# A change to a kernel

A Trainium2 kernel in raw Bass. Each change is traced through the code before it is run; then its result is given, and at the end why.

## The inputs

From the reference program:

~~~python
D_MODEL = 1024
BATCH = 1
SEQ = 512
DEPTH = 1
DEC_BATCH = 1
DEC_SEQ = 1024
PAST_LEN = 128
HEAD_DIM = 64
HQ_A = 8
HKV_A = 2
H_B = 8
D_MIX = (HQ_A + H_B) * HEAD_DIM
SPLITS = (HQ_A * HEAD_DIM,
          HQ_A * HEAD_DIM + HKV_A * HEAD_DIM,
          HQ_A * HEAD_DIM + 2 * HKV_A * HEAD_DIM,
          HQ_A * HEAD_DIM + 2 * HKV_A * HEAD_DIM + H_B * HEAD_DIM,
          HQ_A * HEAD_DIM + 2 * HKV_A * HEAD_DIM + 2 * H_B * HEAD_DIM)
D_IN = HQ_A * HEAD_DIM + 2 * HKV_A * HEAD_DIM + 3 * H_B * HEAD_DIM
WINDOW = 128
BLK = 128
ROPE_THETA = 500000.0
ROT_DIM = HEAD_DIM // 4
GRID_W = 64
NA_ROWS = 8
NA_COLS = 16
NA_QROWS = 2
N_COLBLK = GRID_W // NA_COLS
KEY_COLS = 2 * NA_COLS
N_EXPERTS = 16
CAP_FACTOR = 2
D_EXPERT = 2 * D_MODEL
RMS_EPS = 1e-6
NEG_INF = -1e30
kernel_name = "hymba_window_natten_ec_moe_encoder"
_drawn_inputs = setup_inputs
def setup_inputs(seed: int = 0) -> dict:
    key = jax.random.key(seed)
    ks = jax.random.split(key, 16)
    f32 = jnp.float32
    nrm = lambda k, shape, s: jax.random.normal(k, shape, f32) * s
    return {
        "x_prompt": nrm(ks[0], (BATCH, SEQ, D_MODEL), 1.0),
        "x_sample": nrm(ks[1], (DEC_BATCH, DEC_SEQ, D_MODEL), 1.0),
        "g_attn": 1.0 + nrm(ks[2], (DEPTH, D_MODEL), 0.01),
        "w_in": nrm(ks[3], (DEPTH, D_MODEL, D_IN), D_MODEL ** -0.5),
        "g_out_a": 1.0 + nrm(ks[4], (DEPTH, HQ_A * HEAD_DIM), 0.01),
        "g_out_b": 1.0 + nrm(ks[5], (DEPTH, H_B * HEAD_DIM), 0.01),
        "sink_a": nrm(ks[6], (DEPTH, HQ_A), 0.5),
        "rpb_b": nrm(ks[7], (DEPTH, H_B, 2 * NA_ROWS - 1, 2 * NA_COLS - 1), 0.1),
        "w_out": nrm(ks[8], (DEPTH, D_MIX, D_MODEL), D_MIX ** -0.5),
        "g_ffn": 1.0 + nrm(ks[9], (DEPTH, D_MODEL), 0.01),
        "w_router": nrm(ks[10], (DEPTH, D_MODEL, N_EXPERTS), D_MODEL ** -0.5),
        "w_gate": nrm(ks[11], (DEPTH, N_EXPERTS, D_MODEL, D_EXPERT), D_MODEL ** -0.5),
        "w_up": nrm(ks[12], (DEPTH, N_EXPERTS, D_MODEL, D_EXPERT), D_MODEL ** -0.5),
        "w_down": nrm(ks[13], (DEPTH, N_EXPERTS, D_EXPERT, D_MODEL), D_EXPERT ** -0.5),
        "g_final": 1.0 + nrm(ks[14], (D_MODEL,), 0.01),
    }
def setup_inputs(seed=0):
    import zlib
    import numpy as np
    out = dict(_drawn_inputs(seed))
    spreads = {}
    factors = {'g_attn': 3.62,
     'g_out_a': 7.271,
     'g_out_b': 17.638,
     'sink_a': 64.0,
     'g_ffn': 6.211,
     'g_final': 32.886}
    for name, (base, spread) in spreads.items():
        noise = np.random.default_rng([zlib.crc32(name.encode()), seed]).standard_normal(out[name].shape)
        drawn = base * np.exp(spread * noise) if base else spread * noise
        out[name] = __import__('jax').numpy.asarray(drawn.astype(out[name].dtype))
    for name, factor in factors.items():
        out[name] = (out[name] * factor).astype(out[name].dtype)
    return out
~~~

## The kernel

This version passes the check below. Parts that the changes do not touch are left out, as marked.

~~~python
import numpy as np
from contextlib import ExitStack
import concourse.bass as bass
from concourse import mybir
F32 = mybir.dt.float32
F32R = mybir.dt.float32r
BF16 = mybir.dt.bfloat16
U32 = mybir.dt.uint32
ACT = mybir.ActivationFunctionType
ALU = mybir.AluOpType
AX = mybir.AxisListType
P = 128
D = 1024
DT = D // P
S_TOK, P_TOK = 1024, 512
TOK = S_TOK + P_TOK
TILES = TOK // P
S_TILES = S_TOK // P
GROUP = 512
G_TILES = GROUP // P
GROUPS = TOK // GROUP
HD = 64
# ... lines 23 to 25 left out
QA, KA, VA, QB, KB = 4, 1, 1, 4, 4
# ... lines 27 to 31 left out
CHUNKS = TURNED + VB
# ... lines 33 to 37 left out
EXPERTS = 16
DF = 2048
FT = DF // P
S_CAP, P_CAP = 2 * S_TOK // EXPERTS, 2 * P_TOK // EXPERTS
CAP = S_CAP + P_CAP
SEGMENTS = 4
SEG_AT = 32
SEG_ROWS = SEG_AT * (SEGMENTS - 1) + EXPERTS
PROMPT_AT = 2 * SEG_AT
S_SEG, P_SEG = S_TOK // 2, P_TOK // 2
class Tokens:
    def __init__(self, sample, prompt):
        self.sample, self.prompt = sample, prompt
    def at(self, rows, chunk, first, n):
        if first < S_TOK:
            return self.sample[rows, chunk, first:first + n]
        return self.prompt[rows, chunk, first - S_TOK:first - S_TOK + n]
class Values:
    def __init__(self, sample, prompt):
        self.sample, self.prompt = sample, prompt
    def tiles(self, first, n):
        if first < S_TILES:
# ... lines 60 to 67 stand in the diff
    def __init__(self, ident, eps, band, sink, gain_out, ident_in, eps_set, later_in):
        self.ident, self.eps, self.band, self.sink, self.gain_out = ident, eps, band, sink, gain_out
        self.ident_in, self.eps_set, self.later_in = ident_in, eps_set, later_in
class Lead:
    FIRST_LO, HI = 6, 4
    def __init__(self, keep, lows, rows, sb, sem):
        late, v_rows = keep.w_late, keep.v.sample[:].rearrange("p t c -> p (t c)")
        self.w = [rows[:, j, :] for j in range(self.FIRST_LO)] + [v_rows, keep.k.sample[:, self.HI, :]]
        self.w_lo = [lows[:, j, :] for j in range(self.FIRST_LO)] + [late[:, self.HI + 1, :], late[:, self.HI, :]]
        self.w_hi = [late[:, j, :] for j in range(self.HI)]
        self.m_hi, self.m_lo = sb("ld_m_hi", [P, DT, P], F32R)[:], sb("ld_m_lo", [P, DT, P], F32R)[:]
        self.x2 = [keep.k.prompt[:, 2 * i:2 * i + 2, :].rearrange("p a c -> p (a c)") for i in range(2)]
        self.w_in = [sem(f"ld_w_in{i}") for i in range(DT)]
        self.hi_m, self.lo_m, self.hi_w, self.lo_w = (sem(f"ld_{n}") for n in ("hi_m", "lo_m", "hi_w", "lo_w"))
class Mixed:
    PARTS = 1 + 2
    def __init__(self, q):
        self.q = q
# ... lines 86 to 96 left out
def turn_rows(nc, banks, src, ident, turned):
# ... lines 98 to 101 left out
    for last in both_halves:
        last.then_inc(turned, 1)
class Route:
    def __init__(self, rows, best, at, lists, gates, index, steps):
        self.rows, self.best, self.at, self.lists, self.gates, self.index = rows, best, at, lists, gates, index
        self.steps = steps
def buffers(nc, ctx):
    def sb(name, shape, dt=F32):
        return ctx.enter_context(nc.sbuf_tensor(name, shape, dt))
    def ps(name, shape, dt=F32):
        return ctx.enter_context(nc.psum_tensor(name, shape, dt))
    def sem(name):
        return ctx.enter_context(nc.semaphore(name))
    return sb, ps, sem
# ... lines 116 to 122 left out
def inverse_root(dve, step, done, ss, rt, tmp, out, scale):
    mean, sq, corr = tmp
    dve.reciprocal(out, rt).then_inc(step, 1)
    dve.tensor_scalar(mean, ss, scale, EPS, ALU.mult, ALU.add).then_inc(step, 1)
    dve.wait_ge(step, done + 2)
    dve.tensor_tensor(sq, out, out, ALU.mult).then_inc(step, 1)
    dve.wait_ge(step, done + 3)
    dve.tensor_tensor(corr, sq, mean, ALU.mult).then_inc(step, 1)
    dve.wait_ge(step, done + 4)
    dve.tensor_scalar(sq, corr, -0.5, 1.5, ALU.mult, ALU.add).then_inc(step, 1)
    dve.wait_ge(step, done + 5)
    dve.tensor_tensor(out, out, sq, ALU.mult).then_inc(step, 1)
    dve.wait_ge(step, done + 6)
WAITING = [60, 40, 8]
SQUARED_AT = [2, 5, 8, 11]
# ... lines 138 to 144 stand in the diff
        W_SLOTS, AHEAD, OUTS, PAIR = 3, 2, 4, 2
        xr = sb("pj_xr", [P, DT, GROUP])
        rs_wide = sb("pj_rs_wide", [P, G_TILES, P])
        junk = rs_wide[:].rearrange("p t c -> p (t c)").bitcast(BF16)
        gain = sb("pj_gain", [P, DT])
        ident, eps = shared.ident, shared.eps
# ... lines 151 to 164 left out
        turned = sb("pj_turned", [P, GROUP])
# ... lines 166 to 170 left out
        eps_set = shared.eps_set
# ... lines 172 to 177 left out
        widened, turned_back, spread_out = (sem(f"pj_{n}") for n in ("widened", "turned_back", "spread_out"))
# ... lines 179 to 189 left out
        near_taken = sem("pj_near_taken")
        block = ctx.enter_context(nc.Block())
        N = GROUPS * CHUNKS
        RAWS = ROTATED + VA
        SCALED = TURNED - RAWS
# ... lines 195 to 202 stand in the diff
            return (G_TILES + 1) * (g + 1)
        def rs_turned_with(g):
            return 2 * g + 1
        def v_turned_with(g):
            return 2 * g + 2
        def rows(t):
            return keep.q.sample[:, QA + t, :] if t < G_TILES else spare
# ... lines 210 to 212 left out
        @block.sync
        def _(sp):
# ... lines 215 to 231 left out
            def store_near(g):
                for k, t in enumerate(LAST_ORDER):
                    sp.wait_ge(near_taken, g * G_TILES + k + 1)
                    sp.dma_start(d["v"][g * G_TILES + t], near[:, t, :]).then_inc(keep.near_stored, 16)
# ... lines 236 to 243 left out
            sp.dma_start(keep.q.sample[:, QA:QA + G_TILES, :], d["x"][0].rearrange("t p e -> p t e")).then_inc(x_in, 16)
            load_tables(0)
            sp.dma_start(ident[:], d["ident"]).then_inc(shared.ident_in, 16)
            sp.dma_start(shared.band[:], d["band"]).then_inc(shared.later_in, 16)
            sp.dma_start(shared.sink[:], d["sink"]).then_inc(shared.later_in, 16)
            sp.dma_start(shared.gain_out[:], d["g_out"]).then_inc(shared.later_in, 16)
            for i in range(N):
                g, n = divmod(i, CHUNKS)
                following, _n = next_group(i)
                if i + W_SLOTS < N:
# ... lines 254 to 259 left out
                    if n == ROTATED + 3:
                        load_tables(following)
                if n == 3 and g:
                    store_near(g - 1)
            store_near(GROUPS - 1)
# ... lines 265 to 271 stand in the diff
                act.wait_ge(w_in[i % W_SLOTS], 16 * (i // W_SLOTS + 1))
                if i >= W_SLOTS:
                    act.wait_ge(chunk_done, i - W_SLOTS + 1)
                act.activation(w_hi[:, i % W_SLOTS, :, :].rearrange("p j c -> p (j c)"),
                               w[:, i % W_SLOTS, :], ACT.Copy).then_inc(hi_w, 1)
# ... lines 277 to 283 left out
            def take_root(g):
                tiles = slice(g * G_TILES, (g + 1) * G_TILES)
                act.wait_ge(squared, root_with(g) - 1)
                act.activation(rt[:, tiles], ss[:, tiles], ACT.Sqrt, bias=eps[:, 0:1],
                               scale=1.0 / D).then_inc(squared, 1)
# ... lines 289 to 294 left out
            act.wait_ge(eps_set, 1)
# ... lines 296 to 309 left out
            for i in range(N + 1):
                if 0 < i:
# ... lines 312 to 318 left out
                    elif q == CHUNKS - 1:
                        if g:
                            act.wait_ge(keep.near_stored, 16 * G_TILES * g)
# ... lines 322 to 341 left out
        def _(dve):
# ... lines 343 to 348 left out
            def invert(g):
                tiles = slice(g * G_TILES, (g + 1) * G_TILES)
# ... lines 351 to 355 left out
                dve.tensor_copy(rs_wide[:], rs[:, tiles].unsqueeze(2).broadcast_to([P, G_TILES, P])).then_inc(widened, 1)
            def spread(g):
# ... lines 358 to 361 left out
                dve.tensor_tensor(cos[:], cos[:], rs_row[:], ALU.mult).then_inc(spread_out, 1)
                dve.tensor_tensor(sin[:], sin[:], rs_row[:], ALU.mult).then_inc(spread_out, 1)
# ... lines 364 to 369 left out
            def rotate(g, q):
# ... lines 371 to 373 left out
                dve.stream_shuffle(turned[:], mine, TURN).then_inc(rotated, 1)
                dve.wait_ge(rotated, 3 * r + 1)
                dve.tensor_tensor(turned[:], turned[:], sin[:], ALU.mult).then_inc(rotated, 1)
                dve.tensor_tensor(mine, mine, cos[:], ALU.mult).then_inc(rotated, 1)
# ... lines 378 to 380 left out
                dve.tensor_tensor(dst, mine, turned[:], ALU.add).then_inc(again_done, 1)
                dve.wait_ge(again_done, r + 1)
            def scale_out(g, q):
                t0, src = g * GROUP, out_of(g, q)[:]
                dve.wait_ge(chunk_done, g * CHUNKS + q + 1)
                if q < FIRST_KB:
                    dst = keep.q.at(slice(0, P), QA + q - FIRST_QB, t0, GROUP)
                    dve.tensor_tensor(dst.rearrange("p (s r c) -> p r s c", s=STRIPS, r=Q_ROWS),
                                      src.rearrange("p (r s c) -> p r s c", s=STRIPS, r=Q_ROWS),
                                      rs_row[:].rearrange("p (r s c) -> p r s c", s=STRIPS, r=Q_ROWS),
                                      ALU.mult).then_inc(scaled, 1)
                else:
                    dve.scalar_tensor_tensor(out=keep.k.at(slice(0, P), KA + q - FIRST_KB, t0, GROUP), in0=src,
                                             scalar=SCALE, in1=rs_row[:], op0=ALU.mult,
                                             op1=ALU.mult).then_inc(scaled, 1)
# ... lines 396 to 403 left out
            for i in range(N + 2):
# ... lines 405 to 417 left out
                if q == ROTATED and g < GROUPS:
                    tiles = slice(g * G_TILES, (g + 1) * G_TILES)
                    dve.wait_ge(turned_back, v_turned_with(g))
                    dve.tensor_tensor(keep.v.tiles(g * G_TILES, G_TILES), v_ps[:].rearrange("p (t c) -> p t c", t=G_TILES),
                                      rs[:, tiles].unsqueeze(2).broadcast_to([P, G_TILES, P]), ALU.mult).then_inc(v_copied, 1)
# ... lines 423 to 429 left out
        def _(pe):
# ... lines 431 to 438 left out
            def turn_roots(g):
                pe.wait_ge(widened, g + 1)
# ... lines 441 to 445 left out
            pe.wait_ge(eps_set, 2)
            for _ in range(WAITING[0]):
                nc.tensor.matmul(near_ps[G_TILES - 1][:, 0:2 * P], blank[:, 0:P], blank, start=True, stop=True)
            for i in range(N + 1):
                g, n = divmod(i, CHUNKS)
                if i < N:
# ... lines 452 to 479 left out
                    if n == TURNED_AT[g]:
                        if g == 0:
                            pe.wait_ge(shared.ident_in, 16)
                        turn_roots(g)
                g, q = divmod(i - 1, CHUNKS)
                if q == ROTATED:
                    pe.wait_ge(taken, g * RAWS + RAWS)
                    if g:
                        pe.wait_ge(v_copied, g)
                        pe.wait_ge(near_taken, g * G_TILES)
                    for t in range(G_TILES):
                        c = slice(t * P, (t + 1) * P)
# ... lines 492 to 498 stand in the diff
KEY_COL = [0, 8, 24, 40]
STRIP_COLS = [24, K_COLS, K_COLS, 24]
BIAS_STRIPS = [0, 1, 3]
NEAR_KEYS = 12 * K_COLS
V_ROWS = P // K_COLS
NEAR_ROWS = [(0, 0, 12), (8, 4, 12), (0, 0, 8)]
GRID_H = [16, 16, 8]
V_TILES = [(0, V_ROWS * i) for i in range(4)] + [(S_TOK, V_ROWS * i) for i in range(2)]
class Window:
    def __init__(self, tile, first_key, keys, mask_at):
        self.window = True
        self.tile, self.first_key, self.keys, self.mask_at = tile, first_key, keys, mask_at
        self.tiles, self.tile_keys = keys // P, P
class Near:
    def __init__(self, number, kind, strip):
        self.window = False
        self.number, self.kind, self.strip = number, kind, strip
        self.group = 0 if kind < 2 else S_TOK
        self.q_row, self.k_row, self.rows = NEAR_ROWS[kind]
        self.cols = STRIP_COLS[strip]
        self.keys = self.rows * self.cols
        self.tiles, self.tile_keys = self.rows // V_ROWS, V_ROWS * self.cols
        self.v_tiles = [V_TILES.index((self.group, self.k_row + V_ROWS * i)) for i in range(self.tiles)]
def attention_blocks():
    window = []
    for first, tiles in ((0, S_TILES), (S_TILES, TILES - S_TILES)):
# ... lines 525 to 531 left out
def attend(nc, d, keep, shared, lead):
    ctx = ExitStack()
    with ctx:
        sb, ps, sem = buffers(nc, ctx)
        blocks = attention_blocks()
        units = [(b, pair, bi) for bi, b in enumerate(blocks) for pair in range(PAIRS)]
        N = len(units)
        sample = [bi for bi, b in enumerate(blocks) if (b.first_key < S_TILES if b.window else b.kind < 2)]
        SAMPLE_DONE = sample[-1]
        WINDOWS_DONE = [bi for bi in sample if blocks[bi].window][-1]
# ... lines 542 to 554 stand in the diff
        score = [ps(f"at_score{i}", [P, 512]) for i in range(SCORES)]
# ... lines 556 to 562 stand in the diff
            if b.window:
# ... lines 564 to 582 stand in the diff
        weighed = sem("at_weighed")
        kept = sem("at_kept")
        block = ctx.enter_context(nc.Block())
        @block.sync
        def _(sp):
            def load_bias(n):
                b = blocks[near_start[n] // PAIRS]
                slot, strip = n % BIASES, BIAS_STRIPS.index(1 if b.strip == 2 else b.strip)
                sp.dma_start(bias[:, slot, :, 0:b.keys],
                             d["near_bias"][b.kind, strip][:, :, 0:b.keys]).then_inc(bias_in[slot], 16)
            def load_values(n):
                strip, i = divmod(n, len(V_TILES))
                first = V_TILES[i][0] // GRID_W + V_TILES[i][1]
                cols = STRIP_COLS[strip]
                rows = d["v_grid"][first:first + V_ROWS, KEY_COL[strip]:KEY_COL[strip] + cols, :]
                sp.dma_start(v_near[0:V_ROWS * cols, n % V_SLOTS, :], rows).then_inc(v_in[strip % 2], 16)
            load_bias(0)
            sp.wait_ge(keep.near_stored, 16 * TILES)
            for n in range(len(V_TILES)):
                load_values(n)
            for n in range(1, BIASES):
                load_bias(n)
            values = len(V_TILES)
            for step in range(len(blocks) + 2):
                if step < len(blocks):
                    b = blocks[step]
                    if not b.window and b.number + BIASES < len(near_start):
                        sp.wait_ge(added, 2 * PAIRS * (step + 1))
                        load_bias(b.number + BIASES)
                bi = step - 2
                if bi < 0:
                    continue
                sp.wait_ge(kept, PAIRS * (bi + 1))
                done = len(V_TILES) * sum(x.kind == 2 for x in blocks[:bi + 1] if not x.window)
                for n in range(values, min(values + 2, V_SLOTS + done, len(V_TILES) * STRIPS)):
                    load_values(n)
                    values = n + 1
                if LOADING <= bi < LOADING + DT - 1:
                    j = bi - LOADING
# ... lines 622 to 635 stand in the diff
                act.wait_ge(lead.w_in[j], 16)
                act.activation(lead.w_hi[j], lead.w[j], ACT.Copy,
                               scale=shared.gain_out[:, j:j + 1]).then_inc(lead.hi_w, 1)
            for u in range(STEPS):
# ... lines 640 to 647 stand in the diff
                    if u >= PROBS // 2:
                        act.wait_ge(flipped_ps, 2 * (u - PROBS // 2) + 2)
                    pair, n = units[u][1], b.keys + b.window
                    for h in range(2):
                        act.wait_ge(added, 2 * u + h + 1)
                        act.activation(probs[:, (2 * u + h) % PROBS, 0:n],
                                       raw[:, 2 * pair + h, NEAR_KEYS - b.keys:NEAR_KEYS - b.keys + n],
                                       ACT.Exp, bias=neg_top[:, r, h:h + 1], scale=-1.0,
                                       accum_out=sums[:, r, h:h + 1]).then_inc(exped, 1)
                if u == N - 1:
                    act.wait_ge(kept, PAIRS * (FIRST_TILES + 1))
                    for dst, src in mixed.parts(0, lead.m_hi):
                        act.activation(dst, src, ACT.Copy).then_inc(lead.hi_m, 1)
                if N <= u < N + LEAD_SPLITS:
                    split(u - N)
        @block.vector
        def _(dve):
            dve.wait_ge(shared.later_in, 48)
            dve.tensor_scalar(neg_sink[:], sink[:], -1.0, None, ALU.mult).then_inc(negated, 1)
            dve.wait_ge(negated, 1)
# ... lines 668 to 673 stand in the diff
                    if not b.window and pair == 0:
                        dve.wait_ge(bias_in[b.number % BIASES], 16 * (b.number // BIASES + 1))
                    for h in range(2):
                        dve.wait_ge(scored, 2 * u + h + 1)
                        if b.window:
                            add = band[:, b.mask_at:b.mask_at + b.keys]
                            above = neg_sink[:, 2 * pair + h:2 * pair + h + 1]
                        else:
                            add = bias[:, b.number % BIASES, 2 * pair + h, 0:b.keys]
                            above = 3.0e38
                        dve.tensor_tensor_reduce(out=raw[:, 2 * pair + h, NEAR_KEYS - b.keys:NEAR_KEYS],
# ... lines 685 to 704 stand in the diff
                        dve.tensor_tensor(dst, src, hi.bitcast(F32), ALU.subtract).then_inc(lead.lo_m, 1)
                if N <= u < N + LEAD_SPLITS:
                    j = u - N
                    dve.wait_ge(lead.hi_w, j + 1)
                    dve.scalar_tensor_tensor(out=lead.w_lo[j], in0=lead.w[j], scalar=shared.gain_out[:, j:j + 1],
                                             in1=lead.w_hi[j].bitcast(F32), op0=ALU.mult,
                                             op1=ALU.subtract).then_inc(lead.lo_w, 1)
        @block.tensor
        def _(pe):
            def fill(n):
                both = ident[:].bitcast(BF16)
                for _ in range(n):
                    nc.tensor.matmul(score[2][:, 0:2 * P], both[:, 0:P], both, start=True, stop=True)
            for u in range(STEPS):
                if u < N:
                    b, pair, bi = units[u]
                    for h in range(2):
                        if 2 * u + h >= SCORES:
                            pe.wait_ge(added, 2 * u + h - SCORES + 1)
                        rows = slice(h * HD, (h + 1) * HD)
                        q = queries(u, rows)
                        if b.window:
                            k = keep.k.at(rows, 0, b.first_key * P, b.keys)
                        else:
                            k_rows = keep.k.at(rows, KA + pair, b.group + b.k_row * GRID_W, b.rows * GRID_W)
                            k = k_rows.rearrange("p (r c) -> p r c", c=GRID_W)[:, :, KEY_COL[b.strip]:KEY_COL[b.strip] + b.cols]
                        nc.tensor.matmul(score[(2 * u + h) % SCORES][:, 0:b.keys], q, k, start=True, stop=True).then_inc(scored, 1)
                if 0 <= u - FLIP < N:
                    v = u - FLIP
                    tiles, span = units[v][0].tiles, units[v][0].tile_keys
                    for i in range(2):
# ... lines 736 to 747 stand in the diff
                    if 0 <= v < N:
                        b, pair, bi = units[v]
                        if not b.window and pair == 0:
                            pe.wait_ge(v_in[b.strip % 2], 16 * len(V_TILES) * (b.strip // 2 + 1))
                        if v >= 2:
                            pe.wait_ge(kept, v - 1)
                        for h in range(2):
                            pe.wait_ge(copied[h], v + 1)
                        tiles, span = b.tiles, b.tile_keys
                        for i in range(tiles):
                            for h in range(2):
                                if b.window:
                                    values = keep.v.tiles(b.first_key + i, 1)[:, 0, h * HD:(h + 1) * HD]
                                else:
# ... lines 762 to 768 stand in the diff
                    pe.wait_ge(added, 2 * N)
                if u >= N:
                    fill(3 if u < STEPS - 1 else 8)
S_ROUNDS, P_ROUNDS = S_CAP // 8, P_CAP // 8
EARLY_ROUNDS = {S_TILES + 1: (1, 1, 1), S_TILES + 2: (1, 1, 1), S_TILES + 3: (1, 1, 1), S_TILES + 4: (1, 1, 0)}
# ... lines 774 to 776 left out
SAMPLE_ROWS, ALL_ROWS, PROMPT_ROWS = (
    (slice(0, SEG_AT + EXPERTS), S_SEG), (slice(0, SEG_ROWS), S_SEG), (slice(PROMPT_AT, SEG_ROWS), P_SEG))
# ... lines 779 to 796 left out
def mix(nc, d, keep, route, shared, lead):
    ctx = ExitStack()
    with ctx:
        sb, ps, sem = buffers(nc, ctx)
# ... lines 801 to 808 left out
        gain_out, ident, eps = shared.gain_out, shared.ident, shared.eps
# ... lines 810 to 846 left out
        topped, exped, inverted, aff_made = (sem(f"mx_{n}") for n in ("topped", "exped", "inverted", "aff_made"))
# ... lines 848 to 850 left out
        block = ctx.enter_context(nc.Block())
# ... lines 852 to 859 left out
        def _(sp):
            for t in range(2):
                sp.dma_start(x[t], d["x_tiles"][t]).then_inc(x_in[t], 16)
            sp.dma_start(gain_ffn[:], d["g_ffn"]).then_inc(late_in, 16)
            sp.dma_start(w_router[:], d["w_router"]).then_inc(late_in, 16)
            sp.dma_start(gain_router[:], d["g_router"]).then_inc(late_in, 16)
            sp.dma_start(gather_parts[:], d["gather_parts"]).then_inc(late_in, 16)
            for t in range(TILES):
                if t + 2 < TILES:
                    sp.wait_ge(summed, summed_with(t, A))
                    sp.dma_start(x[t % 2], d["x_tiles"][t + 2]).then_inc(x_in[t % 2], 16)
                sp.wait_ge(summed, summed_with(t, B))
                sp.dma_start(d["acc_tiles"][t], x2[t % 2]).then_inc(x2_out[t % 2], 16)
                sp.wait_ge(normed2, t + 1)
                sp.dma_start(d["h_tiles"][t], h[t % 2]).then_inc(h_out[t % 2], 16)
            for i in range(2):
                sp.wait_ge(x2_out[i], 16 * TILES // 2)
                sp.wait_ge(h_out[i], 16 * TILES // 2)
        @block.gpsimd
        def _(pool):
            pool.memset(ones[:], 1.0).then_inc(ready, 1)
            pool.memset(route.rows[:], -2.0).then_inc(ready, 1)
            pool.memset(route.best[:], 0.0).then_inc(ready, 1)
            pool.memset(route.lists[:], 0.0).then_inc(ready, 1)
            for t in range(TILES):
                own = squares[:, t % 2, :, :].rearrange("p (l j) c -> p l j c", l=2)
                pool.wait_ge(mixed_squared, Mixed.PARTS * (t + 1))
                pool.tensor_tensor(own[:, :, 0:2, :], own[:, :, 0:2, :], own[:, :, 2:4, :], ALU.add).then_inc(paired, 1)
                pool.wait_ge(paired, t + 1)
                if t >= 2 * PAIR:
                    pool.wait_ge(tallied, (t - 2 * PAIR) // PAIR + 1)
                pool.tensor_tensor(partial[:, t % (2 * PAIR), :, :], own[:, :, 0, :], own[:, :, 1, :],
                                   ALU.add).then_inc(folded, 1)
        LAST = TILES - 1
        @block.scalar
        def _(act):
            def take_root2(t):
                act.wait_ge(squared, t + 1)
                act.activation(rt2[:], ss2[:], ACT.Sqrt, bias=eps[:], scale=1.0 / D).then_inc(root2, 1)
# ... lines 899 to 931 left out
            for s in range(1, TILES + 1):
# ... lines 933 to 952 left out
                act.activation(e_aff[:], bank[6][:, LOGITS], ACT.Exp, bias=neg_top[:], scale=rs2[:],
                               accum_out=e_sum[:]).then_inc(exped, 1)
# ... lines 955 to 963 left out
        def _(dve):
# ... lines 965 to 982 left out
            def scale_h(t):
                if t >= 2:
                    dve.wait_ge(h_out[t % 2], 16 * (t // 2))
                dve.scalar_tensor_tensor(out=h[t % 2], in0=x2[t % 2], scalar=rs2[:],
                                         in1=gain_ffn[:], op0=ALU.mult, op1=ALU.mult).then_inc(normed2, 1)
# ... lines 988 to 991 left out
            def add(t, part):
# ... lines 993 to 998 left out
                for k in range(2):
# ... lines 1000 to 1003 left out
                    dve.scalar_tensor_tensor(out=x2[t % 2][:, c], in0=bank_of(t, part, k)[:],
                                             scalar=rs1[:, i % 2, col:col + 1],
                                             in1=(x if part == A else x2)[t % 2][:, c],
                                             op0=ALU.mult, op1=ALU.add).then_inc(summed, 1)
# ... lines 1008 to 1052 left out
        def _(pe):
            def project(s, part, pieces):
                for k, j in pieces:
                    if s == 0:
                        pe.wait_ge(lo_w, j + 1)
                    c = slice(k * HALF, (k + 1) * HALF)
                    last = three_pass(nc, bank_of(s, part, k)[:], (m_hi[s % 2][:, j, :], m_lo[s % 2][:, j, :]),
                                      (w_hi[j][:, c], w_lo[j][:, c]), j % 4 == 0, j % 4 == 3)
                    if j % 4 == 3:
                        last.then_inc(projected, 1)
# ... lines 1063 to 1124 left out
class Choice:
    def __init__(self, sem, second, mine, span, halves, upper, bank):
        self.halves, self.upper = halves, upper
        self.listed, self.turned, self.taken = sem("ch_listed"), sem("ch_turned"), sem("ch_taken")
        self.compared, self.moved, self.done = sem("ch_compared"), sem("ch_moved"), sem("ch_done")
        self.prepared = sem("ch_prepared")
        self.second, self.mine, self.span, self.bank = second, mine, span, bank
# ... lines 1132 to 1153 left out
def choose(dve, route, ch):
# ... lines 1155 to 1160 left out
    turned = ch.bank[:, 0:2 * SEG_ROWS].rearrange("p (l s e) -> p l s e", l=2, e=EXPERTS)
# ... lines 1162 to 1191 left out
FIN_BATCHES = [slice(0, 6), slice(6, 9), slice(9, 12)]
FIN_LOAD, FIN_STORE = 9, 19
FIN_SQUARES = [5, 6, 7, 8, 9, 10, 13, 14, 16, 17, 18, 20]
FIN_ROOTS = [11, 16, 20]
FIN_NORMS = [12, 13, 14, 15, 16, 17, 17, 18, 18, 20, 20, 20]
FIN_LAST = [4, 5]
def experts(nc, d, route, shared):
    ctx = ExitStack()
    with ctx:
        sb, ps, sem = buffers(nc, ctx)
# ... lines 1202 to 1205 left out
        ident, eps = shared.ident, shared.eps
# ... lines 1207 to 1260 left out
        eps_set = sem("fi_eps_set")
# ... lines 1262 to 1268 left out
        block = ctx.enter_context(nc.Block())
# ... lines 1270 to 1280 left out
        def _(sp):
            sp.dma_start(gain[:], d["g_final"]).then_inc(const_in, 16)
            def load_w(e, c):
                sp.wait_ge(lo_w, e * W_CHUNKS + c + 1)
                if c == SLOTS:
                    sp.wait_ge(gathered_s, (e + 1) * 16)
                    sp.wait_ge(gathered_p, (e + 1) * 16)
                sp.dma_start(w[:, c % SLOTS, :], d["w_experts"][e, c]).then_inc(w_in[c % SLOTS], 16)
            def load_fin(t):
                if t >= FIN_SLOTS:
                    sp.wait_ge(fin_moved[t % FIN_SLOTS], stored_at(t - FIN_SLOTS))
                sp.dma_start(fin[:, t % FIN_SLOTS, :], d["acc_tiles"][t]).then_inc(fin_moved[t % FIN_SLOTS], 16)
            def store_fin(t):
                sp.wait_ge(normed, t + 1)
                sp.dma_start(d["out_tiles"][t], fin[:, t % FIN_SLOTS, :]).then_inc(fin_moved[t % FIN_SLOTS], 16)
            with sp.Fori(0, LAST) as e:
                for c in range(W_CHUNKS):
                    load_w(e, c)
            for c in range(W_CHUNKS):
                load_w(LAST, c)
                if c == FIN_LOAD:
                    sp.wait_ge(y_free, LAST + START)
                if 0 <= c - FIN_LOAD < FIN_SLOTS // 2:
                    load_fin(2 * (c - FIN_LOAD))
                    load_fin(2 * (c - FIN_LOAD) + 1)
                if c >= FIN_STORE:
                    store_fin(c - FIN_STORE)
                    if c - FIN_STORE >= 2:
                        load_fin(c - FIN_STORE - 2 + FIN_SLOTS)
            for t in range(W_CHUNKS - FIN_STORE, TILES):
                store_fin(t)
                if t - 2 + FIN_SLOTS < TILES:
                    load_fin(t - 2 + FIN_SLOTS)
        @block.gpsimd
        def _(pool):
# ... lines 1316 to 1388 left out
        P_LOW, S_LOW = CAP, CAP + P_CAP
# ... lines 1390 to 1393 left out
        X_ROWS = [slice(i * P_CAP, (i + 1) * P_CAP) for i in range(FILLS)]
# ... lines 1395 to 1405 left out
        def _(act):
# ... lines 1407 to 1409 left out
            def high_x(turns, i):
                src, hi, _ = x_parts(i)
# ... lines 1412 to 1481 left out
            def finish_squares(c):
# ... lines 1483 to 1488 left out
                if c in FIN_ROOTS:
                    tiles = FIN_BATCHES[FIN_ROOTS.index(c)]
# ... lines 1491 to 1498 left out
        def _(dve):
# ... lines 1500 to 1515 left out
            def expert(e, last=False):
                spans, halves = e * SPANS, e * HALVES
                for c in range(W_CHUNKS + 1):
# ... lines 1519 to 1522 left out
                    if up_of(c) is not None:
# ... lines 1524 to 1529 left out
                        dve.tensor_tensor(hid[:], up_sum[:], silu[:], ALU.mult).then_inc(hidden, 1)
# ... lines 1531 to 1541 left out
                    elif last and c == W_CHUNKS:
# ... lines 1543 to 1545 left out
                        dve.tensor_tensor(last_s[:, WIDE:D], y_s[:, WIDE:D], gain[:, WIDE:D], ALU.mult).then_inc(gained, 1)
                        invert_last(0)
                        dve.wait_ge(gained, 2 * HALVES)
                        dve.tensor_scalar(last_s, last_s, last_rs[:, 0:1], None, ALU.mult).then_inc(rooted, 1)
                    elif c in DOWN_STEP:
# ... lines 1551 to 1558 left out
                        dve.tensor_scalar(y_p[:, k * WIDE:(k + 1) * WIDE], y_p_sum[:], gate_p[:, 0:1], None,
                                          ALU.mult).then_inc(p_scaled, 1)
# ... lines 1561 to 1573 left out
            def add_p(k):
                c, n = slice(k * WIDE, (k + 1) * WIDE), LAST * HALVES + k + 1
                if k == 0:
                    dve.wait_ge(y_free, LAST + START)
                    dve.wait_ge(rows_in, 32)
                    dve.wait_ge(eps_set, 1)
                dve.wait_ge(chunk_done, LAST * W_CHUNKS + (P_LAST if k else DOWN_STEP[0]) + START)
                dve.scalar_tensor_tensor(out=y_p_sum[:], in0=y_ps[k][1][0:P_CAP, :], scalar=last_gate_p, in1=x_p[0:P_CAP, c],
                                         op0=ALU.mult, op1=ALU.add).then_inc(y_summed, 1)
                dve.wait_ge(y_summed, n + START)
                dve.wait_ge(y_lowered, n)
                dve.scalar_tensor_tensor(out=y_p[:, c], in0=y_low[:], scalar=last_gate_p, in1=y_p_sum[:],
                                         op0=ALU.mult, op1=ALU.add).then_inc(added_p, 1)
            def add_s(k):
                c = slice(k * WIDE, (k + 1) * WIDE)
                dve.wait_ge(chunk_done, LAST * W_CHUNKS + DOWN_STEP[k] + START)
                dve.scalar_tensor_tensor(out=y_s[:, c], in0=y_ps[k][0], scalar=last_gate_s, in1=x_s[:, c],
                                         op0=ALU.mult, op1=ALU.add).then_inc(added_s, 1)
# ... lines 1592 to 1599 left out
            def finish_norms(c):
                if c in FIN_ROOTS:
                    b = FIN_ROOTS.index(c)
                    tiles = FIN_BATCHES[b]
# ... lines 1604 to 1608 left out
                for t in range(TILES):
                    if FIN_NORMS[t] == c:
                        x = fin[:, t % FIN_SLOTS, :]
                        dve.scalar_tensor_tensor(out=x, in0=x, scalar=rs[:, t:t + 1], in1=gain[:], op0=ALU.mult,
                                                 op1=ALU.mult).then_inc(normed, 1)
# ... lines 1614 to 1617 left out
        def _(pe):
            def turn_x(src, banks):
                for j in range(banks[0].shape[-1] // P_CAP):
                    c = slice(j * P_CAP, (j + 1) * P_CAP)
                    turned = [nc.tensor.transpose(banks[i][:, c], src[X_ROWS[i], j * P:(j + 1) * P],
# ... lines 1623 to 1629 left out
            def fill(n):
                both = ident[:].bitcast(BF16)
# ... lines 1632 to 1640 left out
            def expert(e, last=False):
# ... lines 1642 to 1652 left out
                def multiply_down(c, out, first_row, sample=True, prompt=True):
                    slot = c % SLOTS
                    for r in range(ROWS4):
                        n = first_row + r
                        hi, lo = (x[:, slot, r * WIDE:(r + 1) * WIDE] for x in (w_hi, w_lo))
                        s_hi, both, s_lo = ht[:, n, 0:S_CAP], ht[:, n, S_CAP:S_LOW], ht[:, n, S_LOW:2 * CAP]
# ... lines 1659 to 1706 left out
def program(nc, d):
# ... lines 1708 to 1716 left out
    with ExitStack() as outer:
        sb, _, sem = buffers(nc, outer)
# ... lines 1719 to 1727 left out
        ident, eps = sb("ident", [P, P]), sb("eps", [P, 1])
        with ExitStack() as middle:
            sb, _, _ = buffers(nc, middle)
            shared = Shared(
                ident, eps, sb("band", [P, WINDOW_KEYS]), sb("sink", [P, 2 * PAIRS]), sb("gain_out", [P, DT]),
                *(sem(n) for n in ("ident_in", "eps_set", "later_in")))
            with ExitStack() as later:
                later_sb, _, _ = buffers(nc, later)
                w_late = later_sb("ld_w_late", [P, KA + KB + 1, S_TOK], F32R)
            k_s = sb("k_s", [P, KA + KB, S_TOK])
            v_s = sb("v_s", [P, S_TILES, P])
            q_s = sb("q_s", [P, QA + QB, S_TOK])
            with ExitStack() as early:
                early_sb, _, _ = buffers(nc, early)
                x1_hi = early_sb("x1_hi", [P, DT, GROUP], F32R)
# ... lines 1743 to 1752 stand in the diff
            lead = Lead(keep, lows, sb("ld_w", [P, Lead.FIRST_LO, D]), sb, sem)
            attend(nc, d, keep, shared, lead)
            mix(nc, d, keep, route, shared, lead)
        experts(nc, d, route, shared)
def columns():
    qa0, ka0, va0 = 0, 512, 640
    qb0, kb0, vb0 = 768, 1280, 1792
    span = lambda a, n=P: list(range(a, a + n))
    out = [span(qa0 + HD * c, HD) + span(qa0 + HD * (c + 4), HD) for c in range(QA)]
    out += [span(ka0), span(va0)]
    out += [span(qb0 + P * c) for c in range(QB)] + [span(kb0 + P * c) for c in range(KB)]
    return np.array(out), np.array(span(vb0, NEAR_WIDTH))
def near_positions(kind, strip):
    q0, k0, _ = NEAR_ROWS[kind]
# ... lines 1767 to 1788 left out
def layouts(i):
# ... lines 1790 to 1794 left out
    turned, near = columns()
# ... lines 1796 to 1841 left out
~~~

## The check

Each version is built for the chip and then run in the instruction-level simulator with its race detector on. The run must end, and the outputs must be finite and agree with the reference within bounds. A version can fail by a data race, a semaphore race, a deadlock, NaN or inf, wrong values, a read of memory that it has not written, or a refusal by the build. The simulator fills memory that was never written with NaN and refuses most reads of bytes that still belong to an earlier tile.

## Change 1, to the kernel above

~~~diff
--- before.py
+++ after.py
@@ -60,8 +60,8 @@
             return self.sample[:, first:first + n, :]
         return self.prompt[:, first - S_TILES:first - S_TILES + n, :]
 class Heads:
-    def __init__(self, q, k, v, flipped, x1_hi, x1_lo, w_late, near_stored):
-        self.q, self.k, self.v, self.flipped = q, k, v, flipped
+    def __init__(self, q, k, v, x1_hi, x1_lo, w_late, near_stored):
+        self.q, self.k, self.v = q, k, v
         self.x1_hi, self.x1_lo, self.w_late = x1_hi, x1_lo, w_late
         self.near_stored = near_stored
 class Shared:
@@ -138,7 +138,7 @@
 ROOTED_AT, REFINED_AT = 12, 13
 SPLIT_AT = [6 + j for j in range(DT)]
 TURNED_AT = [2, 0, 0]
-def project(nc, d, keep, shared):
+def project(nc, d, keep, shared, spares):
     ctx = ExitStack()
     with ctx:
         sb, ps, sem = buffers(nc, ctx)
@@ -195,8 +195,7 @@
         LAST_ORDER = [1, 0, 2, 3]
         def out_of(g, n):
             return out_ps[(g * TURNED + n) % OUTS]
-        flat = keep.flipped[:].rearrange("p f k -> p (f k)")
-        spare, blank = flat[:, D:2 * D], flat[:, 0:P].bitcast(BF16)
+        spare, blank = spares[:, 1, :], spares[:, 0, 0:P].bitcast(BF16)
         def squared_with(t):
             return t + t // G_TILES + 1
         def root_with(g):
@@ -265,7 +264,7 @@
         @block.gpsimd
         def _(pool):
             pool.memset(eps[:], EPS).then_inc(eps_set, 1)
-            pool.memset(flat[:, 0:P], 0.0).then_inc(eps_set, 1)
+            pool.memset(spares[:, 0, 0:P], 0.0).then_inc(eps_set, 1)
         @block.scalar
         def _(act):
             def split(i):
@@ -492,7 +491,8 @@
                         last = nc.tensor.transpose(v_ps[:, c], raw[:, ROTATED % 2, c], ident[:])
                     last.then_inc(turned_back, 1)
 WINDOW_KEYS = 3 * P
-FLIPS = 6
+FLIPS = 3
+BLOCKS_FLIPPED = 7
 PAIRS = 4
 LEAD_SPLITS = 4
 STRIPS, Q_ROWS, Q_COLS, K_COLS = 4, 8, 16, 32
@@ -542,13 +542,13 @@
         FIRST_TILES = [bi for bi, b in enumerate(blocks) if not b.window and b.kind == 0][-1]
         LOADING = WINDOWS_DONE
         near_start = {b.number: PAIRS * bi for bi, b in enumerate(blocks) if not b.window}
-        PROBS, STATS, BIASES, V_SLOTS, SCORES = 8, 8, 2, 2 * len(V_TILES), 4
+        PROBS, STATS, BIASES, V_SLOTS, SCORES = 4, 8, 2, 2 * len(V_TILES), 4
         bias = sb("at_bias", [P, BIASES, 2 * PAIRS, NEAR_KEYS])
         ident, band, sink = shared.ident, shared.band, shared.sink
         neg_sink = sb("at_neg_sink", [P, 2 * PAIRS])
         raw = sb("at_raw", [P, 2 * PAIRS, NEAR_KEYS + 1])
         probs = sb("at_probs", [P, PROBS, NEAR_KEYS + 1])
-        flipped = keep.flipped
+        flipped = sb("at_flipped", [P, FLIPS, BLOCKS_FLIPPED, P])
         mixed = Mixed(keep.q)
         neg_top, sums, rden = (sb(f"at_{n}", [P, STATS, 2]) for n in ("neg_top", "sums", "rden"))
         v_near = sb("at_v_near", [P, V_SLOTS, PAIRS * P])
@@ -556,7 +556,7 @@
         flip_ps = [ps(f"at_flip{i}", [P, 512]) for i in range(2)]
         mixed_ps = [ps(f"at_mixed{i}", [P, 512]) for i in range(2)]
         ROWS = [slice(i * HD, (i + 1) * HD) for i in range(2)]
-        INVERT, FLIP, WEIGH, OUT = 1, 2, 3, 4
+        FLIP, WEIGH, OUT = 2, 3, 4
         STEPS = N + OUT + 1
         def queries(v, rows):
             b, pair, _ = units[v]
@@ -564,19 +564,16 @@
                 return keep.q.at(rows, pair, b.tile * P, P)
             return keep.q.at(rows, QA + pair, b.kind * GROUP + b.strip * P, P)
         def flip_to(v, i):
-            tiles = units[v][0].tiles
-            both = flipped[0:units[v][0].tile_keys, 2 * v % FLIPS:2 * v % FLIPS + 2, 0:tiles * P]
-            return both.rearrange("p h (c q) -> p h c q", q=P)[:, :, :, i * HD:(i + 1) * HD]
+            return flipped[:, v % FLIPS, 0:2 * units[v][0].tiles + 1, i * HD:(i + 1) * HD]
         def flip_from(v, i):
-            tiles = units[v][0].tiles
-            return flip_ps[i][0:units[v][0].tile_keys, 0:2 * tiles * HD].rearrange("p (h c q) -> p h c q", h=2, q=HD)
+            blocks = 2 * units[v][0].tiles + 1
+            return flip_ps[i][:, 0:blocks * HD].rearrange("p (b q) -> p b q", q=HD)
         bias_in = [sem(f"at_bias_in{i}") for i in range(BIASES)]
         negated = sem("at_negated")
         scored = sem("at_scored")
         added = sem("at_added")
         exped = sem("at_exped")
         inverted = sem("at_inverted")
-        shared_out = sem("at_shared_out")
         flipped_ps = sem("at_flipped_ps")
         copied = [sem("at_copied_act"), sem("at_copied_dve")]
         v_in = [sem(f"at_v_in{i}") for i in range(2)]
@@ -622,14 +619,6 @@
                     sp.dma_start(lead.w[j], d["w_out"][j]).then_inc(lead.w_in[j], 16)
                 if bi == SAMPLE_DONE:
                     sp.dma_start(lead.w[DT - 1], d["w_out"][DT - 1]).then_inc(lead.w_in[DT - 1], 16)
-        @block.gpsimd
-        def _(pool):
-            for v in range(N):
-                b, r = units[v][0], v % STATS
-                pool.wait_ge(inverted, v + 1)
-                for h in range(2):
-                    p = probs[:, (2 * v + h) % PROBS, 0:b.keys]
-                    pool.tensor_scalar(p, p, rden[:, r, h:h + 1], None, ALU.mult).then_inc(shared_out, 1)
         @block.scalar
         def _(act):
             def split(j):
@@ -640,8 +629,8 @@
                 if 0 <= u - FLIP < N:
                     v = u - FLIP
                     act.wait_ge(flipped_ps, 2 * v + 1)
-                    if 2 * v >= FLIPS:
-                        act.wait_ge(weighed, v - FLIPS // 2 + 1)
+                    if v >= FLIPS:
+                        act.wait_ge(kept, v - FLIPS + 1)
                     act.activation(flip_to(v, 0), flip_from(v, 0), ACT.Copy).then_inc(copied[0], 1)
                 if u < N:
                     b, r = units[u][0], u % STATS
@@ -668,6 +657,10 @@
             dve.tensor_copy(raw[:, :, NEAR_KEYS:], neg_sink[:].unsqueeze(2)).then_inc(negated, 1)
             dve.wait_ge(negated, 2)
             for u in range(STEPS):
+                if 0 <= u - FLIP < N:
+                    v, r = u - FLIP, (u - FLIP) % STATS
+                    dve.wait_ge(exped, 2 * v + 2)
+                    dve.reciprocal(rden[:, r, :], sums[:, r, :]).then_inc(inverted, 1)
                 if u < N:
                     b, pair, bi = units[u]
                     r = u % STATS
@@ -685,20 +678,17 @@
                                                  in0=score[(2 * u + h) % SCORES][:, 0:b.keys], in1=add, scale=-1.0, scalar=above,
                                                  op0=ALU.add, op1=ALU.min,
                                                  accum_out=neg_top[:, r, h:h + 1]).then_inc(added, 1)
-                if 0 <= u - INVERT < N:
-                    v, r = u - INVERT, (u - INVERT) % STATS
-                    dve.wait_ge(exped, 2 * v + 2)
-                    dve.reciprocal(rden[:, r, :], sums[:, r, :]).then_inc(inverted, 1)
                 if 0 <= u - FLIP < N:
                     v = u - FLIP
                     dve.wait_ge(flipped_ps, 2 * v + 2)
-                    if 2 * v >= FLIPS:
-                        dve.wait_ge(weighed, v - FLIPS // 2 + 1)
+                    if v >= FLIPS:
+                        dve.wait_ge(kept, v - FLIPS + 1)
                     dve.tensor_copy(flip_to(v, 1), flip_from(v, 1)).then_inc(copied[1], 1)
                 if 0 <= u - OUT < N:
                     v = u - OUT
                     dve.wait_ge(weighed, v + 1)
-                    dve.tensor_copy(queries(v, slice(0, P)), mixed_ps[v % 2][:, 0:P]).then_inc(kept, 1)
+                    dve.tensor_tensor(queries(v, slice(0, P)), mixed_ps[v % 2][:, 0:P],
+                                      flipped[:, v % FLIPS, 2 * units[v][0].tiles, :], ALU.mult).then_inc(kept, 1)
                 if u == N:
                     dve.wait_ge(lead.hi_m, Mixed.PARTS)
                     for (dst, src), (hi, _) in zip(mixed.parts(0, lead.m_lo), mixed.parts(0, lead.m_hi)):
@@ -736,12 +726,17 @@
                         if v >= 1:
                             pe.wait_ge(copied[i], v)
                     for h in range(2):
-                        pe.wait_ge(shared_out, 2 * v + h + 1)
+                        pe.wait_ge(exped, 2 * v + h + 1)
                         for c in range(tiles):
                             turned = [nc.tensor.transpose(
                                 flip_ps[i][0:span, (h * tiles + c) * HD:(h * tiles + c + 1) * HD],
                                 probs[ROWS[i], (2 * v + h) % PROBS, c * span:(c + 1) * span], ident[ROWS[i], ROWS[i]])
                                 for i in range(2)]
+                    pe.wait_ge(inverted, v + 1)
+                    c, r = slice(2 * tiles * HD, (2 * tiles + 1) * HD), v % STATS
+                    turned = [nc.tensor.transpose(flip_ps[i][:, c],
+                                                  rden[ROWS[i], r, :].unsqueeze(2).broadcast_to([HD, 2, HD]),
+                                                  ident[ROWS[i], ROWS[i]]) for i in range(2)]
                     for last in turned:
                         last.then_inc(flipped_ps, 1)
                 for v in (u - WEIGH,):
@@ -762,7 +757,7 @@
                                     slot = (len(V_TILES) * b.strip + b.v_tiles[i]) % V_SLOTS
                                     values = v_near[0:span, slot, pair * P + h * HD:pair * P + (h + 1) * HD]
                                 last = nc.tensor.matmul(mixed_ps[v % 2][h * HD:(h + 1) * HD, 0:P], values,
-                                                        flipped[0:span, (2 * v + h) % FLIPS, i * P:(i + 1) * P],
+                                                        flipped[0:span, v % FLIPS, h * tiles + i, :],
                                                         start=i == 0, stop=i == tiles - 1, tile_position=(0, h * HD))
                         last.then_inc(weighed, 1)
                 if u == N:
@@ -1743,10 +1738,11 @@
                 x1_lo = early_sb("x1_lo", [P, DT, GROUP], F32R)
             q_p, k_p = sb("q_p", [P, QA + QB, P_TOK]), sb("k_p", [P, KA + KB, P_TOK])
             v_p = sb("v_p", [P, TILES - S_TILES, P])
-            flipped = sb("at_flipped", [P, FLIPS, NEAR_KEYS])
-            keep = Heads(Tokens(q_s, q_p), Tokens(k_s, k_p), Values(v_s, v_p), flipped, x1_hi, x1_lo,
+            keep = Heads(Tokens(q_s, q_p), Tokens(k_s, k_p), Values(v_s, v_p), x1_hi, x1_lo,
                          w_late, sem("near_stored"))
-            project(nc, d, keep, shared)
+            with ExitStack() as once:
+                once_sb, _, _ = buffers(nc, once)
+                project(nc, d, keep, shared, once_sb("pj_spare", [P, 2, D]))
             with ExitStack() as later:
                 later_sb, _, _ = buffers(nc, later)
                 lows = later_sb("ld_w_lo", [P, Lead.FIRST_LO, D], F32R)
~~~

### Trace

1. The diff, in order.
   - `Heads` loses `flipped`.
   - `project` takes `spares`. `spare` becomes `spares[:, 1, :]`, `blank` becomes `spares[:, 0, 0:P]`, and the gpsimd memset follows.
   - `FLIPS` goes from 6 to 3, `BLOCKS_FLIPPED = 7` is new, and `PROBS` goes from 8 to 4.
   - `flipped` becomes `at_flipped [P, 3, 7, P]` inside `attend`; `flip_to` and `flip_from` are recut to `2*tiles + 1` blocks over all partitions.
   - `INVERT` and `shared_out` go, with the gpsimd block that scaled `probs`.
   - ACT and DVE flip copies wait on `kept` instead of `weighed`.
   - The reciprocal moves to the head of DVE's step, two units behind.
   - The output copy becomes a multiply by the last flipped block.
   - PE waits `exped`, then `inverted`, and adds a pair of transposes of `rden`.
   - `program` allocates `pj_spare [P, 2, D]` in a nested stack around `project`.

2. Early memory. Counted from the start of `q_p`: `q_p` is 16384 B, `k_p` 10240, `v_p` 2048, so the next tensor starts at 28672. Old `flat[:, D:2*D]` began 4096 further, at 32768; `spares[:, 1, :]` also begins at 32768. Old and new `blank` both begin at 28672. `x1_hi` and `x1_lo` alias 0 to 32768, so the overlap with `blank` is the same 512 bytes and `spare` still starts past `x1`. The memset writes all of `blank`, and PE waits `eps_set` 2. The unused rest of row 0 keeps this layout. Does anything else read `keep.flipped`? Every printed use is replaced.

3. SBUF totals. During `project`, 8192 replaces 9216. During `attend`, `flipped` takes 3*7*128*4 = 10752 against 9216, while `probs` falls from 12320 to 6160. Both shrink.

4. Moved addresses. `store_near(GROUPS - 1)` may still be reading `near` when `attend` starts, since only its sync queue waits `keep.near_stored, 16 * TILES`. Could an early writer now sit on `near`? `project`'s buffers move down 1024. From the same origin, `ld_w` with `m_hi` and `m_lo` ends at 61440, `bias` at 86016, `neg_sink` and `raw` at 98368, `probs` at 104528, `flipped` at 115296, and `v_near` starts at 115488 (formerly 120096). `v_near` is loaded only after the wait. A `near` at or above the old `v_near` start remains clear of early writers, because it moved by 1024 and `v_near` by 4608. The allocation line of `near` is left out, as is what a Block's end drains, so a lower place stays open; nothing printed shows a clash.

5. The new transpose. `rden[ROWS[i], r, :].unsqueeze(2).broadcast_to([HD, 2, HD])` is 64 partitions by 128 elements, element (h, d) = `rden[q, h]`. Its transpose is 128 by 64 with row h*64+d, column q. `flip_ps[i][:, c]` is 128 by 64, which agrees. For tiles = 3, `c` is 384:448, and 448*4 = 1792 B fits one 2 KiB bank; for tiles = 2 it is 256:320. i = 0 and i = 1 use different row tiles but separate banks, as the Trainium skill's rule on row tiles sharing a bank asks. All operands are fp32. The step-0 middle dim lies along the partition, so dim 0 stays a plain row step. Whether the builder's transpose takes a three-dim input is not printed; the Trainium skill does not say.

6. Layout after the flip. Probability block h*tiles+c is written at `(h * tiles + c) * HD` and read as `flipped[0:span, v % FLIPS, h * tiles + i, :]`: same numbering. Query half i lands in columns i*64 onward. `mixed_ps` has partitions h*64+d and 128 query columns, so block `2*tiles` holds exactly 1/sum per element. Multiplying after the weighted sum is algebraically the old scaling. `Exp` is taken against the row bound, so unscaled values stay moderate. The multiply has one PSUM tensor and one SBUF tensor, legal on VectorE.

7. Narrow near strips. `cols` = 24 gives span 96, yet `flip_from` reads all 128 partitions. Are partitions 96 to 127 of columns 0:384 unwritten? Full-span units, three-tile windows above all, write them; the order inside `attention_blocks` is left out, though loading `v_rows` from `WINDOWS_DONE` and the last weight only at `SAMPLE_DONE` puts sample windows ahead of the last near units. If windows lead, unit tile 1 with 3 tiles fills 0:384 on every partition. The copied stale rows are not used: the matmul reads `0:span`, and the final block is written on all 128 partitions. So values cannot be affected; only a strict unwritten-read test with near blocks first could object.

8. `probs` reuse. At u = 2, ACT waits `flipped_ps` 2; at u = 50, 98. Unit v raises it to 2v+2 on its two last transposes, after all its probability transposes, and the skill states that matmuls complete in program order. Slots (2u+h)%4 at u = 2 are 0 and 1, those of unit 0. Covered.

9. `flipped` reuse. At v = 3 both copies wait `kept` 1, so unit 0's multiply is done; that followed `weighed` 1, so its matmuls are done too. In general `kept` v-2 covers unit v-3. The multiply reads ACT's half too: DVE waits `weighed` v+1, and PE waited both `copied` at v+1 before those matmuls. Ordered through PE.

10. Statistics. `reciprocal` for v follows `exped` 2v+2; PE reads after `inverted` v+1. Slot v%8 is rewritten at v+8, long after DVE's own wait on `flipped_ps` 2v+2. ACT rewrites `sums` at u = v+8 after `flipped_ps` 2(u-2)+2, which implies `inverted` for v. DVE rewrites `raw` and `neg_top` at u after `exped` 2(u-2)+2, covering units u-4 and u-8.

11. Deadlock. At step u: DVE's head needs ACT's exp u-2; PE scores need `added` through u-2; PE flips u-2 after that reciprocal; ACT copies u-2, then exps u. ACT's copy needs `kept` u-4, made at DVE step u-1 from PE's weigh of u-5 at step u-2. DVE's `added` for u comes before its flip wait, and PE's scores for u come before its flips. No cycle. At the tail, v = N-1 flips at N+1, weighs at N+2, is kept at N+3, inside `STEPS` = N+5.

12. Bank reuse and removed waits. PE rewrites `flip_ps[i]` only after `copied[i]` v, which covers the new seventh block too. `mixed_ps[v % 2]` waits `kept` v-1, unit v-2. Removing the gpsimd block removes only `shared_out`, whose one consumer moved to `exped`.

13. Forecast: a pass is expected. The riskiest new access is DVE's multiply of a block half-filled by ACT, closed by `pe.wait_ge(copied[h], v + 1)` and `dve.wait_ge(weighed, v + 1)`. What remains is the broadcast transpose at the build, the wide read of narrow strips, and the shifted addresses against the last `near` stores.

Verdict before the run: it passes the check (chance of passing: 77 in 100).

### Result

The version was refused by the build.

~~~text
AssertionError: matmul: the stationary operand (lhsT) lowers to [[16, 64], [1, 2], [0, 64]], which must be a [K, M] pattern with exactly one free dimension (got 3 dims including the partition dim); slice or rearrange lhsT so its free dims merge (the compiler back end: "RHS AP can only have one free dimension")
  line 1835, in kernel: program(nc, d)
  line 1750, in program: attend(nc, d, keep, shared, lead)
  line 702, in attend: @block.tensor
  line 737, in _: turned = [nc.tensor.transpose(flip_ps[i][:, c],
~~~

## Trying a fix

The build refuses the `rden` transpose. Its input lowers to [[16, 64], [1, 2], [0, 64]]: 64 partitions of row 16, `STATS` 8 times 2, then two sums at step 1, then 64 repeats at step 0. A transpose makes that input the stationary operand, which may have one free dimension, and steps 1 and 0 cannot merge. Step 5 left this open; the line the change added, `rden[ROWS[i], r, :].unsqueeze(2).broadcast_to([HD, 2, HD])`, sets it off. The `probs` transposes pass one contiguous slice each. A repair has to supply 128 contiguous reciprocals per row. DVE's `reciprocal` can write them from a broadcast of `sums`. Two slots of 128 suffice: in each step DVE waits for `flipped_ps` 2v+2 before the next reciprocal, so no eight-slot buffer is needed.

~~~diff
--- before.py
+++ after.py
@@ -551,5 +551,6 @@
         flipped = sb("at_flipped", [P, FLIPS, BLOCKS_FLIPPED, P])
         mixed = Mixed(keep.q)
-        neg_top, sums, rden = (sb(f"at_{n}", [P, STATS, 2]) for n in ("neg_top", "sums", "rden"))
+        neg_top, sums = (sb(f"at_{n}", [P, STATS, 2]) for n in ("neg_top", "sums"))
+        rden = sb("at_rden", [P, 2, P])
         v_near = sb("at_v_near", [P, V_SLOTS, PAIRS * P])
         score = [ps(f"at_score{i}", [P, 512]) for i in range(SCORES)]
@@ -661,5 +662,6 @@
                     v, r = u - FLIP, (u - FLIP) % STATS
                     dve.wait_ge(exped, 2 * v + 2)
-                    dve.reciprocal(rden[:, r, :], sums[:, r, :]).then_inc(inverted, 1)
+                    dve.reciprocal(rden[:, v % 2, :].rearrange("p (h d) -> p h d", h=2),
+                                   sums[:, r, :].unsqueeze(2).broadcast_to([P, 2, HD])).then_inc(inverted, 1)
                 if u < N:
                     b, pair, bi = units[u]
@@ -734,7 +736,7 @@
                                 for i in range(2)]
                     pe.wait_ge(inverted, v + 1)
-                    c, r = slice(2 * tiles * HD, (2 * tiles + 1) * HD), v % STATS
+                    c = slice(2 * tiles * HD, (2 * tiles + 1) * HD)
                     turned = [nc.tensor.transpose(flip_ps[i][:, c],
-                                                  rden[ROWS[i], r, :].unsqueeze(2).broadcast_to([HD, 2, HD]),
+                                                  rden[ROWS[i], v % 2, :],
                                                   ident[ROWS[i], ROWS[i]]) for i in range(2)]
                     for last in turned:
~~~

The stationary operand becomes 64 partitions by 128 contiguous elements, the shape of a full `probs` block. `rden` grows from 64 to 1024 bytes per partition, within the 4608 bytes the change freed, and `v_near` still starts below its former place. DVE's wait on `flipped_ps` orders each slot's reuse. What remains is a fault behind the build stop, chiefly the 128-partition flip copies of narrow strips in step 7; a pass is likelier than not. Chance of passing: 77 in 100.

The patched version passed the check.

The run confirms that a contiguous 128-element input gets the `rden` transposes past the build, and that two slots of `rden` pass the simulator; it was not run on a chip. The patch cures the fault for the check, the wait on `flipped_ps` having been there already. It gives up 960 bytes per partition of the space saved. The try's sentence "A repair has to supply 128 contiguous reciprocals per row" is too strict: the message asks for exactly one free dimension, and the two entries at step 1 are reciprocals of the sums, not the sums themselves. Mending on PE, one transpose per head with a single step-0 free dim, is untried.

## Why change 1 failed

Two free dims that each count more than one element merge only if the outer step equals the inner step times the inner count; with an inner step of 0 that product is 0, and the outer step here is 1. The rule that the stationary operand has one free dimension comes from the message. Before the change `rden` never reached PE: Pool read it as a per-partition scalar, `rden[:, r, h:h + 1]`.

On a chip. The build refuses this version, so no program exists and nothing reaches a chip.

The trace in hindsight. Step 5 had the operand in hand and let it go: "Whether the builder's transpose takes a three-dim input is not printed". Step 13 then listed it as a leftover doubt and forecast a pass. Step 5 also misdescribed the pattern: "The step-0 middle dim" is in fact the innermost dim, and the middle one has step 1. The test of whether the two merge was not made.

The printed code gives a hint. The printed attention matmuls and transposes use a stationary operand with one free dim: `q`, `values`, the `probs` slice. The near `k`, rearranged to `p r c` and cut by columns, keeps two free dims, and it is the moving operand. Among these, the new transpose alone puts such a pattern on the stationary side. That contrast marks the place, though the rule itself comes from the message.

The byte counts of step 3 recount correctly. The patch leaves the wide read of step 7 as it was, and the patched version ran without objection.

To carry over. When a change feeds a broadcast or rearranged view to a transpose or as a matmul's stationary operand, write its [step, count] pairs and check that the free dims merge into one; a step-0 inner dim under a step-1 dim does not.
